# A change to a kernel

A Trainium2 kernel in Tile. Each change is traced through the code before it is run; then its result is given, and at the end why.

## The inputs

From the reference program:

~~~python
D_MODEL = 1024
BATCH = 1
SEQ = 256
DEPTH = 1
DEC_BATCH = 1
DEC_SEQ = 1024
PAST_LEN = 256
GRID_W = 64
MIX_WIDTH = D_MODEL
CONV_WIDTH = MIX_WIDTH // 2
SSD_WIDTH = MIX_WIDTH - CONV_WIDTH
SSD_HEAD_DIM = 64
SSD_HEADS = SSD_WIDTH // SSD_HEAD_DIM
SSD_GROUPS = 2
HEADS_PER_GROUP = SSD_HEADS // SSD_GROUPS
D_STATE = 128
CHUNK = 128
KSIZE = 3
D_FF = 2816
N_MOD = 6
EPS = 1e-6
SSD_CONV_CH = SSD_WIDTH + 2 * SSD_GROUPS * D_STATE
D_IN_PROJ = 3 * CONV_WIDTH + 2 * SSD_WIDTH + 2 * SSD_GROUPS * D_STATE + 2 * SSD_HEADS
kernel_name = "hybrid_shortconv_ssd_convffn_diffusion_step"
_drawn_inputs = setup_inputs
def setup_inputs(seed: int = 0) -> dict:
    key = jax.random.key(seed)
    ks = jax.random.split(key, 32)
    f32 = jnp.float32
    nrm = lambda k, shp, s: jax.random.normal(k, shp, f32) * s
    dt0 = jnp.exp(jax.random.uniform(ks[14], (DEPTH, 2, SSD_HEADS), f32, np.log(1e-3), np.log(1e-1)))
    return {
        "x_prompt": nrm(ks[0], (BATCH, SEQ, D_MODEL), 1.0),
        "x_sample": nrm(ks[1], (DEC_BATCH, DEC_SEQ, D_MODEL), 1.0),
        "state_ssd_fwd": nrm(ks[2], (DEC_BATCH, DEPTH, SSD_HEADS, SSD_HEAD_DIM, D_STATE), 0.5),
        "state_ssd_bwd": nrm(ks[3], (DEC_BATCH, DEPTH, SSD_HEADS, SSD_HEAD_DIM, D_STATE), 0.5),
        "c": nrm(ks[4], (DEC_BATCH, D_MODEL), 1.0),
        "c_ctx": nrm(ks[5], (D_MODEL,), 1.0),
        "g_norm1": 1.0 + nrm(ks[6], (DEPTH, D_MODEL), 0.02),
        "g_norm2": 1.0 + nrm(ks[7], (DEPTH, D_MODEL), 0.02),
        "w_ada": nrm(ks[8], (DEPTH, D_MODEL, N_MOD * D_MODEL), 0.5 * D_MODEL ** -0.5),
        "b_ada": nrm(ks[9], (DEPTH, N_MOD * D_MODEL), 0.02),
        "w_in": nrm(ks[10], (DEPTH, D_MODEL, D_IN_PROJ), D_MODEL ** -0.5),
        "w_conv_short": nrm(ks[11], (DEPTH, KSIZE, CONV_WIDTH), KSIZE ** -0.5),
        "w_conv_ssd": nrm(ks[12], (DEPTH, KSIZE, SSD_CONV_CH), KSIZE ** -0.5),
        "b_conv_ssd": nrm(ks[13], (DEPTH, SSD_CONV_CH), 0.02),
        "dt_bias": jnp.log(jnp.expm1(dt0)),
        "a_log": jnp.log(jax.random.uniform(ks[15], (DEPTH, 2, SSD_HEADS), f32, 1.0, 16.0)),
        "d_skip": 1.0 + nrm(ks[16], (DEPTH, SSD_HEADS), 0.1),
        "g_ssd_norm": 1.0 + nrm(ks[17], (DEPTH, SSD_WIDTH), 0.02),
        "w_out": nrm(ks[18], (DEPTH, MIX_WIDTH, D_MODEL), MIX_WIDTH ** -0.5),
        "w_up": nrm(ks[19], (DEPTH, D_MODEL, 2 * D_FF), D_MODEL ** -0.5),
        "w_ffn_conv": nrm(ks[20], (DEPTH, KSIZE, KSIZE, 2 * D_FF), KSIZE ** -1.0),
        "b_ffn_conv": nrm(ks[21], (DEPTH, 2 * D_FF), 0.02),
        "w_down": nrm(ks[22], (DEPTH, D_FF, D_MODEL), D_FF ** -0.5),
        "g_final": 1.0 + nrm(ks[23], (D_MODEL,), 0.02),
    }
def setup_inputs(seed=0):
    import zlib
    import numpy as np
    out = dict(_drawn_inputs(seed))
    spreads = {}
    factors = {'g_norm2': 8.0, 'd_skip': 3.871, 'g_ssd_norm': 8.0, 'b_ffn_conv': 8.0, 'g_final': 2.9}
    for name, (base, spread) in spreads.items():
        noise = np.random.default_rng([zlib.crc32(name.encode()), seed]).standard_normal(out[name].shape)
        drawn = base * np.exp(spread * noise) if base else spread * noise
        out[name] = __import__('jax').numpy.asarray(drawn.astype(out[name].dtype))
    for name, factor in factors.items():
        out[name] = (out[name] * factor).astype(out[name].dtype)
    return out
~~~

## The kernel

This version passes the check below. Parts that the changes do not touch are left out, as marked.

~~~python
import numpy as np
import concourse.bass as bass
import concourse.tile as tile
from concourse import mybir
F32 = mybir.dt.float32
F32R = mybir.dt.float32r
AF = mybir.ActivationFunctionType
ALU = mybir.AluOpType
PSUM = bass.MemoryType.PSUM
DRAM = bass.MemoryType.DRAM
P = 128
D = 1024
KT = D // P
TP, TS = 256, 1024
TT = TP + TS
L = 128
NH = 8
HD = 64
N_IN = 24
N_FF = 22
GW = 64
EPS = 1e-6
TA = TP + 7 * GW
TB = TT - TA
OA = TP + 6 * GW
OB = TT - OA
GROUPS = [4, 4, 4, 4, 3, 3]
N_LOOP = 2
N_BOUND = 4
_SM = [("g1", 8), ("g2", 8), ("gf", 8), ("wcs", 12), ("wcx", 24), ("bcx", 8), ("dsk", 4),
       ("gsd", 4), ("wff", 44 * 9), ("bff", 44), ("bada", 48), ("cc", 16)]
def _sm_offsets():
    out, o = {}, 0
    for n, w in _SM:
        out[n] = (o, o + w)
        o += w
    return out, o
SMO, SMW = _sm_offsets()
class Norm:
    pass
def body(nc, tc, A):
    cnt = [0]
    def T(pool, shape, tag, bufs, dt=F32):
        cnt[0] += 1
        return pool.tile(list(shape), dt, tag=tag, bufs=bufs, name=f"{tag}_{cnt[0]}")
    def open_pool(name, side="left", **kw):
        if "space" not in kw:
            kw["reuse_waits"] = "tile"
        g = tc.tile_pool(name=name, bufs=1, side=side, **kw)
        return g, g.__enter__()
    def close_pool(g):
        g.__exit__(None, None, None)
    act = nc.scalar.activation
    V = nc.vector
    dma = nc.sync.dma_start
    def tt(out, a, b, op, eng=None):
        (eng or V).tensor_tensor(out=out, in0=a, in1=b, op=op)
    def stt(out, a, s, b, op0, op1):
        V.scalar_tensor_tensor(out=out, in0=a, scalar=s, in1=b, op0=op0, op1=op1)
    def ts(out, a, s1, s2, op0, op1):
        V.tensor_scalar(out=out, in0=a, scalar1=s1, scalar2=s2, op0=op0, op1=op1)
    g_dr, dr = open_pool("dr", space=DRAM)
    g_con, con = open_pool("con")
    g_wst, wst = open_pool("wst")
    sm = T(con, [P, SMW], "sm", 1)
    wff0, wff1 = SMO["wff"]
    dma(sm[:, wff1:], A["sm"][:, wff1:])
    dma(sm[:, 0:wff0], A["sm"][:, 0:wff0])
    def smv(n):
        a, b = SMO[n]
        return sm[:, a:b]
# ... lines 72 to 85 left out
    V.memset(sc, 0.0)
    act(sc[:, :, 0:2], smv("cc").rearrange("p (k v) -> p k v", v=2), AF.Silu)
    mod = T(con, [P, 48, 2], "mod", 1)
    aff = T(con, [P, 2, KT, 2], "aff", 1)
# ... lines 90 to 96 left out
    def pacc():
        return T(ps, [P, 1024], "acc", 2)
    def pst():
        return T(ps, [P, 512], "yp", 1)
    def psa():
        return T(ps, [P, 512], "sa", 3)
    wn = [0]
    def wpair(shape=(P, KT, P)):
        wn[0] += 1
        if wx[0] is not None and wn[0] % 3 == 0:
            return [T(wx[0], shape, t, 1, F32R) for t in ("whx", "wlx")]
        return [T(wst, shape, t, 2, F32R) for t in ("whi", "wlo")]
    def wload(src, lo_eng, raw=None):
        if raw is None:
            raw = T(wst, [P, KT, P], "raw", 2)
        dma(raw, src)
        hi, lo = wpair()
        act(hi, raw, AF.Copy)
        tt(lo, raw, hi.bitcast(F32), ALU.subtract, lo_eng)
        return hi, lo
    def mm3(outs, wh, wl, n, ks=None):
        mms = []
        for k in ks or range(n):
            for o, rh, rl in outs:
                nc.tensor.matmul(o, wh[:, k, :], rh(k), start=k == 0, stop=False)
            for o, rh, rl in outs:
                nc.tensor.matmul(o, wh[:, k, :], rl(k), start=False, stop=False)
            for o, rh, rl in outs:
                mm = nc.tensor.matmul(o, wl[:, k, :], rh(k), start=False, stop=k == n - 1)
            mms.append(mm)
        return mms
    def ada(cc, wt):
        pt = [psa(), psa()]
        for k0 in (0, 4):
            ws = [wt() for _ in range(4)]
            for q, w in enumerate(ws):
                dma(w, A["w_ada"][(k0 + q) * P:(k0 + q + 1) * P, (cc - 2) * 1024:(cc - 1) * 1024])
            for i in range(2):
                for q in (3, 2, 1, 0):
# ... lines 136 to 144 left out
        for i, s in enumerate(ss):
            tp = psa()
            for b in range(4):
                mm = nc.tensor.transpose(tp[:, b * P:(b + 1) * P], s[:, b * P:(b + 1) * P], ident)
                if i == b == 0:
                    after(mm, mid_mm[0])
            b0 = cc * 8 + i * 4
            V.tensor_reduce(out=mod[:, b0:b0 + 4, :],
                            in_=tp.rearrange("p (b g v) -> p b v g", b=4, g=4)[:, :, 0:2, :],
# ... lines 154 to 156 left out
        yield
    def make_aff(i, blk, g):
        stt(aff[:, i], mod[:, blk * 8:(blk + 1) * 8, :], 1.0,
            smv(g).unsqueeze(2).broadcast_to([P, KT, 2]), ALU.add, ALU.mult)
    def col(blk, k, v):
        return mod[:, blk * 8 + k, v:v + 1]
    def after(a, b):
        tc.add_manual_dep(a.ins, b.ins.name, mybir.DependencyInfo(
            mybir.DependencyClass.NoSync, mybir.DependencyReason.DATA), reason="table order")
    def lnexp_table(prev):
        t = nc.scalar.preload_act_table_set("natural_log_exp_and_others")
        after(t, prev)
        return t
    def rstd(out, acc_ap, n, psf, width, prev, behind=None):
        tab = lnexp_table(prev)
        for a in range(0, n, 512):
            b = min(n, a + 512)
            pp = psf()
            mm = nc.tensor.matmul(pp[:, 0:b - a], ones, acc_ap[:, a:b], start=True, stop=True)
            if behind is not None:
                after(mm, behind)
            ln = act(out[:, a:b], pp[:, 0:b - a], AF.Ln, scale=1.0 / width, bias=epsc)
            after(ln, tab)
        return act(out, out, AF.Exp, scale=-0.5)
    xT = A["xT"]
    xp = [T(cv, [P, 4, TP], "xl", 2) for _ in range(2)]
    for q in range(2):
        dma(xp[q], xT[:, 4 * q:4 * q + 4, 0:TP])
    accp = T(cv, [P, 4, TP], "cv", 4)
    sqp = T(cv, [P, 4, TP], "cv", 4)
    act(accp, xp[0], AF.Square)
    act(sqp, xp[1], AF.Square)
# ... lines 189 to 191 left out
    for i in range(2):
        nc.tensor.matmul(pr_p[:, 0:TP], ones, accp[:, i], start=i == 0, stop=i == 1)
    xs = [T(nrm, [P, TS], "x", 8) for _ in range(KT)]
    pr_s = [psa(), psa()]
    for k in range(KT):
        dma(xs[k], xT[:, k, TP:TT])
        q = T(cv, [P, TS], "cv", 4)
        sq = act(q, xs[k], AF.Square)
        if k < 6 and k % 2 == 0:
            qe = q
            continue
# ... lines 203 to 206 left out
    tab = lnexp_table(sq)
    rp = T(cv, [P, TP], "cv", 4)
    rs = T(cv, [P, TS], "cv", 4)
    for r, a, b, src in ((rp, 0, TP, pr_p[:, 0:TP]), (rs, 0, 512, pr_s[0]), (rs, 512, TS, pr_s[1])):
        after(act(r[:, a:b], src, AF.Ln, scale=1.0 / D, bias=epsc), tab)
        act(r[:, a:b], r[:, a:b], AF.Exp, scale=-0.5)
    for q in range(2):
        tt(xp[q], xp[q], rp.unsqueeze(1).broadcast_to([P, 4, TP]), ALU.mult)
    wdt = T(sd, [P, 640], "toks", 1)[:, 0:KT * 32].rearrange("p (k r) -> p k r", r=32)
    dma(wdt, A["w_dt"])
    hp_hi = [T(sd, [P, 4, TP], "bc", 4, F32R) for _ in range(2)]
    hp_lo = [T(sd, [P, 4, TP], "bc", 4, F32R) for _ in range(2)]
    hs_hi, hs_lo = [], []
    modv = mod.rearrange("p (b k) v -> p b k v", k=KT)
# ... lines 221 to 241 left out
    def dtmm(pd, ks, h, n):
        for k in ks:
            q = 32 * (k % 4)
            for a in range(0, n, 512):
                b = min(n, a + 512)
                nc.tensor.matmul(pd[a // 512][q:q + 32, 0:b - a], wdt[:, k, :], h(k)[:, a:b],
                                 start=k < 4, stop=k >= 4, skip_group_check=True,
                                 tile_position=(0, q))
# ... lines 250 to 252 left out
    for k in range(KT):
# ... lines 254 to 261 left out
        tt(x, x, rs, ALU.mult)
        hi = T(hsp, [P, TS], "h", 16, F32R)
        act(hi, x, AF.Identity, scale=aff[:, 0, k, 1:2], bias=col(0, k, 1))
        ts(x, x, aff[:, 0, k, 1:2], col(0, k, 1), ALU.mult, ALU.add)
        lo = T(hsp, [P, TS], "h", 16, F32R)
        tt(lo, x, hi.bitcast(F32), ALU.subtract)
        hs_hi.append(hi)
        hs_lo.append(lo)
        if k == 0:
            pps = [[pp[:, 0:512], pp[:, 512:1024]] for pp in (pacc(), pacc())]
        for t, pp in enumerate(pps):
            for n, (wt, ht) in enumerate(((wh, hi), (wh, lo), (wl, hi))):
                for i in range(2):
                    nc.tensor.matmul(pp[i], wt[:, t, :], ht[:, i * 512:(i + 1) * 512],
                                     start=k == 0 and n == 0, stop=k == KT - 1 and n == 2)
        q, i = k // 4, k % 4
        act(hp_hi[q][:, i], xp[q][:, i], AF.Identity, scale=aff[:, 0, k, 0:1], bias=col(0, k, 0))
        ts(xp[q][:, i], xp[q][:, i], aff[:, 0, k, 0:1], col(0, k, 0), ALU.mult, ALU.add)
        if i == 3:
            dtmm(pd_s, range(k - 3, k + 1), lambda k: xs[k], TS)
            tt(hp_lo[q], xp[q], hp_hi[q].bitcast(F32), ALU.subtract, nc.gpsimd)
    class S:
        pass
    sets = []
    for name, t0, n, v in (("p", 0, TP, 0), ("s", TP, TS, 1)):
        s = S()
        s.name, s.t0, s.T, s.v, s.nc, s.n = name, t0, n, v, n // L, 0
# ... lines 289 to 292 left out
    SP, SS = sets
# ... lines 294 to 296 left out
    def proj(s, m, lo_eng):
        g = proj_halves(s, m, lo_eng)
        next(g)
        return next(g)
    def proj_halves(s, m, lo_eng):
        s.n += 1
        wh, wl = wload(A["w_in"][m], lo_eng, T(nrm, [P, KT, P], "x", 8) if s.name == "p" else None)
        pp = psa() if s.name == "p" and s.n <= 2 else pacc()
        outs = []
        for a, b in s.chunks:
            outs.append((pp[:, a:b], (lambda k, a=a, b=b: s.hi(k)[:, a:b]),
                         (lambda k, a=a, b=b: s.lo(k)[:, a:b])))
        ks = list(range(KT))
        for half in (ks[0:KT // 2], ks[KT // 2:]):
            ends = mm3(outs, wh, wl, KT, half)
            mid_mm[0] = ends[0]
            last_mm.append(ends[-1])
            yield pp[:, 0:s.T]
    def conv1d_sb(out, u, w, n):
        stt(out[:, 1:n], u[:, 0:n - 1], w[0], out[:, 1:n], ALU.mult, ALU.add)
        stt(out[:, 0:n - 1], u[:, 1:n], w[2], out[:, 0:n - 1], ALU.mult, ALU.add)
    def xbc(s, i, out, lo_eng):
        w = [smv("wcx")[:, i * 3 + t:i * 3 + t + 1] for t in range(3)]
        b = smv("bcx")[:, i:i + 1]
        if s.name == "s" and i < N_LOOP:
            u = pps[i]
            for c in range(2):
                act(out[:, c * 512:(c + 1) * 512], u[c], AF.Identity, scale=w[1], bias=b)
            stt(out[:, 1:513], u[0], w[0], out[:, 1:513], ALU.mult, ALU.add)
            stt(out[:, 513:TS], u[1][:, 0:511], w[0], out[:, 513:TS], ALU.mult, ALU.add)
            stt(out[:, 0:511], u[0][:, 1:512], w[2], out[:, 0:511], ALU.mult, ALU.add)
            stt(out[:, 511:TS - 1], u[1], w[2], out[:, 511:TS - 1], ALU.mult, ALU.add)
        else:
            pp = proj(s, 16 + i, lo_eng)
            act(out, pp, AF.Identity, scale=w[1], bias=b)
            conv1d_sb(out, pp, w, s.T)
    def zproj(s, j, lo_eng):
        for _ in zproj_halves(s, j, lo_eng):
            pass
    def zproj_halves(s, j, lo_eng):
        g = proj_halves(s, 12 + j, lo_eng)
        next(g)
        yield
        pp = next(g)
        z = T(cv, [P, s.T], "xl", 2)
        act(z, pp, AF.Copy)
        nc.scalar.dma_start(zd[j, :, s.t0:s.t0 + s.T], z)
        yield
    def outa(s, j, lo_eng):
# ... lines 346 to 359 left out
        v = T(cv, [P, n], "cv", 4)
        act(v, u, AF.Copy, scale=w[1])
        conv1d_sb(v, u, w, n)
        yield
# ... lines 364 to 368 left out
        hi = T(cv, [P, n], "xl", 2, F32R)
        act(hi, v, AF.Copy)
        lo = T(cv, [P, n], "xl", 2, F32R)
        tt(lo, v, hi.bitcast(F32), ALU.subtract)
        dma(oad[j, 0, :, s.t0:s.t0 + n], hi.bitcast(F32))
        dma(oad[j, 1, :, s.t0:s.t0 + n], lo.bitcast(F32))
        yield
    def dtcopy(s, pd):
        d4 = T(wst, [P, s.T], "raw", 2) if s.name == "s" else T(cv, [P, s.T], "cv", 4)
        for a, b in s.chunks:
            act(d4[:, a:b], pd[a // 512][:, 0:b - a], AF.Copy)
        return d4
    def dtstage(s, d4, behind):
        n = s.T
        v = T(cv, [40, n], "cv", 4)
        for a, b in s.chunks:
            p2 = psa()
            mm = nc.tensor.matmul(p2[0:40, 0:b - a], sel, d4[:, a:b], start=True, stop=True)
            if a == 0:
                after(mm, last_mm[-1])
            vi = act(v[:, a:b], p2[0:40, 0:b - a], AF.Identity, bias=rows[:, 1:2])
        tab = lnexp_table(vi)
        after(tab, behind)
# ... lines 392 to 398 left out
        stt(u, w, -1.0, u, ALU.add, ALU.subtract)
        act(w, lw, AF.Exp, scale=-1.0)
        tt(u, u, w, ALU.mult)
        tt(lw, lw, u, ALU.subtract)
# ... lines 403 to 454 left out
    def tok_major(s, c, want_raw, r0):
# ... lines 456 to 471 left out
        return btok, xd, xtok
    def state_step(s, c, st, btok, xd, r0, tag, behind):
        ad = psa()
        for g in range(2):
# ... lines 476 to 479 left out
        new = T(sw[0], [P, 512], tag, 3)
        if st is None:
            act(new, ad, AF.Copy)
        else:
            tt(new.rearrange("p (h q) -> p h q", q=HD), st.rearrange("p (h q) -> p h q", q=HD),
               s.dec[:, c, r0:r0 + 8].unsqueeze(2).broadcast_to([P, NH, HD]), ALU.mult)
            tt(new, ad, new, ALU.add)
        return new
    def ssd_pass1(s):
        st = [None]
        def copies(c):
            if c > 0 or s.name == "p":
                return tok_major(s, c, False, 32)
        def step(c, cp, behind):
            if st[0] is not None:
                dma(s.sbd[c], st[0])
            if cp is not None:
                st[0] = state_step(s, c, st[0], cp[0], cp[1], 32, "sb", behind)
            if c == 0 and s.name == "p":
                dma(A["o_stb"], st[0])
        if s.name == "s":
            st[0] = T(sw[0], [P, 512], "sb", 3)
            dma(st[0], A["st"][:, 1])
        return [(copies, step, c) for c in range(s.nc - 1, -1, -1)]
    def ssd_pass2(s, fill):
        sf = [None]
        if s.name == "s":
            sf[0] = T(sw[0], [P, 512], "sfw", 3)
            dma(sf[0], A["st"][:, 0])
        def front(c):
            cl = slice(c * L, (c + 1) * L)
            u = Norm()
            u.c, u.cl, u.sb = c, cl, None
            if not (s.name == "p" and c == s.nc - 1):
                u.sb = T(sw[0], [P, 512], "sb", 3)
                dma(u.sb, s.sbd[c])
# ... lines 516 to 521 left out
            def step(behind):
                if c < s.nc - 1 or s.name == "p":
                    sf[0] = state_step(s, c, sf[0], btok, xd, 0, "sfw", behind)
# ... lines 525 to 528 left out
        def load(i):
            if i < 2 * s.nc:
                csb = T(sw[0], [P, 8, L], "csb", 4)
                dma(csb, s.csd[i // 2, i % 2].rearrange("a h l -> (a h) l").unsqueeze(0)
                    .broadcast_to([P, 8, L]))
                csbs.append(csb)
        def prep(u, g):
# ... lines 536 to 539 left out
            for a in range(2):
                for h in range(4):
                    r = 32 * a + 4 * g + h
                    act(wm[:, a * 4 + h, :], wm[:, a * 4 + h, :], AF.Exp,
                        bias=s.tok[:, u.c, 0, r:r + 1])
            act(csb, csb, AF.Exp)
            tt(wm[:, 0:4, :], wm[:, 0:4, :], wm[:, 4:8, :], ALU.add)
# ... lines 547 to 550 left out
        def output(u, g, behind):
# ... lines 552 to 554 left out
            for hh in range(4):
# ... lines 556 to 562 left out
                for i, (lt, rr) in enumerate(mms):
                    mm = nc.tensor.matmul(o, lt[:, h * HD:(h + 1) * HD], rr, start=i == 0,
                                          stop=i == len(mms) - 1, tile_position=(0, 64 * (h % 2)))
                    if behind is not None and hh == i == 0:
                        after(mm, behind)
            for j in range(2 * g, 2 * g + 2):
# ... lines 569 to 572 left out
        u = front(0)
        us = [(u, 0), (u, 1)]
        for g in range(2):
            prep(u, g)
        u.step(last_mm[-1])
        for i in range(2 * s.nc):
            behind = fill(s, i)
            if i % 2 == 1 and i + 1 < 2 * s.nc:
                u.step(behind)
            output(*us[i], behind)
            load(i + 3)
            if i + 2 < 2 * s.nc:
                if i % 2 == 0:
                    u = front(i // 2 + 1)
                us.append((u, i % 2))
                prep(*us[-1])
        if s.name == "p":
            dma(A["o_stf"], sf[0])
    PV, PG = nc.vector, nc.gpsimd
    SP.hi = lambda k: hp_hi[k // 4][:, k % 4]
    SP.lo = lambda k: hp_lo[k // 4][:, k % 4]
    xall = T(xy, [P, 4, TP], "xp", 1)
    bcall = T(sd, [P, 4, TP], "bcp", 1)
    SP.X = [xall[:, i] for i in range(4)]
    bcp = [bcall[:, i] for i in range(4)]
    SP.B, SP.C = bcp[0:2], bcp[2:4]
    SS.hi = lambda k: hs_hi[k]
    SS.lo = lambda k: hs_lo[k]
    SS.X = [T(xy, [P, TS], "xs", 4) for _ in range(4)]
    d4_s = dtcopy(SS, pd_s)
    for i in range(N_LOOP):
        xbc(SS, i, SS.X[i], PG)
        act(SS.X[i], SS.X[i], AF.Silu)
    for i in range(8):
        xbc(SP, i, (SP.X + bcp)[i], PG if i % 3 else PV)
        if i == 5:
            pd_p = [psa()]
            dtmm(pd_p, range(KT), lambda k: xp[k // 4][:, k % 4], TP)
            d4_p = dtcopy(SP, pd_p)
    act(xall, xall, AF.Silu)
    silu = act(bcall, bcall, AF.Silu)
    for j in range(4):
        zproj(SP, j, PG if j % 2 else PV)
        if j == 0:
            dts = dtstage(SP, d4_p, silu)
    for j in range(4):
        for _ in outa(SP, j, PG):
            pass
        if j == 0:
            dttok(SP, *dts)
    dts = dtstage(SS, d4_s, silu)
    bcs = [T(sd, [P, TS], "bc", 4) for _ in range(4)]
    SS.B, SS.C = bcs[0:2], bcs[2:4]
    xbcs = SS.X + bcs
    def silu_s(i):
        after(act(xbcs[i], xbcs[i], AF.Silu), SS.last_exp)
    pend = None
    for i in range(N_LOOP, 7):
        xbc(SS, i, xbcs[i], PV)
        if pend is not None:
            next(pend)
# ... lines 634 to 640 left out
        if i < 6:
            pend = ada(i, lambda: T(nrm, [P, 1024], "x", 8))
            next(pend)
    make_aff(1, 4, "g2")
    wx[0] = None
    close_pool(g_nrm)
    g_sw, sw[0] = open_pool("sw")
    mask = sm[:, wff0:wff0 + 2 * L].rearrange("p (a l) -> p a l", a=2)
    dma(mask, A["cst"][:, 168:168 + 256].rearrange("p (a l) -> p a l", a=2))
    SP.mask = SS.mask = mask
    def fillers():
        for j in range(4):
            yield from zproj_halves(SS, j, PG)
        for j in range(4):
            yield from outa(SS, j, PG)
    filler = fillers()
    def fill(s, i):
        for _ in range(2 if s.name == "p" and i < 2 else 1):
            next(filler)
        return mid_mm[0]
    def pairs(scan):
        return [(step, c, copies(c)) for copies, step, c in scan]
    def steps(cps, behind):
        for (step, c, cp), b in zip(cps, behind):
            step(c, cp, b)
    cps = pairs(ssd_pass1(SP))
    xbc(SS, 7, xbcs[7], PV)
    silu_s(7)
    steps(cps, (mid_mm[0], last_mm[-1]))
    scan = ssd_pass1(SS)
    for i in range(0, len(scan), 2):
        cps = pairs(scan[i:i + 2])
        next(filler)
        steps(cps, (mid_mm[0], last_mm[-1]))
    ssd_pass2(SP, fill)
    ssd_pass2(SS, fill)
    for _ in filler:
        pass
    close_pool(g_sw)
    close_pool(g_sd)
    g_ya, ya = open_pool("ya")
    g_yb, yb = open_pool("yb")
    g_gt, gt_ = open_pool("gt")
    mya = [[T(ya, [P, TA], "ya", 8, F32R) for _ in range(2)] for _ in range(4)]
    myb = [[T(yb, [P, OB], "yb", 8, F32R) for _ in range(2)] for _ in range(4)]
    def gate(s, behind):
        n = s.T
        acc = T(gt_, [P, n], "gq", 3)
        for j in range(4):
            z = T(gt_, [P, n], "gz", 2)
            dma(z, zd[j, :, s.t0:s.t0 + n])
            act(z, z, AF.Silu)
            tt(s.X[j], s.X[j], z, ALU.mult)
            if j == 0:
                act(acc, s.X[j], AF.Square)
            else:
                q = T(gt_, [P, n], "gq", 3)
                sq = act(q, s.X[j], AF.Square)
                tt(acc, acc, q, ALU.add)
        r = T(gt_, [P, n], "gq", 3)
        rstd(r, acc, n, pst, 512, sq, behind)
        for j in range(4):
            y = s.X[j]
            stt(y, y, smv("gsd")[:, j:j + 1], r, ALU.mult, ALU.mult)
            parts = [(0, n, mya, s.t0)] if s.name == "p" else \
                [(0, TA - TP, mya, TP), (TA - TP, TS, myb, 0)]
            for a, b, dst, o in parts:
                hi = dst[j][0][:, o:o + b - a]
                act(hi, y[:, a:b], AF.Copy)
                tt(dst[j][1][:, o:o + b - a], y[:, a:b], hi.bitcast(F32), ALU.subtract)
    with tc.high_priority():
        gate(SP, last_mm[-5])
        gate(SS, last_mm[-3])
    close_pool(g_xy)
    close_pool(g_gt)
    close_pool(g_cv)
    close_pool(g_hs)
    close_pool(g_ps)
    g_ps, ps = open_pool("ps2", space=PSUM)
    g_oa, oa = open_pool("oa")
    g_x1, x1p = open_pool("x1")
    g_nt, nt = open_pool("nt")
    g_wx, wx[0] = open_pool("wx")
    g_ob, ob = open_pool("ob", side="right")
    moa = [[T(oa, [P, TA], "oa", 8, F32R) for _ in range(2)] for _ in range(4)]
    for j in range(4):
        for i in range(2):
            dma(moa[j][i].bitcast(F32), oad[j, i, :, 0:TA])
    x1 = [T(x1p, [P, TT], "x1", 8) for _ in range(KT)]
    for k in range(KT):
        dma(x1[k], xT[:, k, :])
    mob = [[T(ob, [P, TB], "ob", 8, F32R) for _ in range(2)] for _ in range(4)]
    for j in range(4):
        for i in range(2):
            dma(mob[j][i].bitcast(F32), oad[j, i, :, TA:TT])
    def pacc2():
        return T(ps, [P, 1024], "acc", 3)
    def pdn():
        return T(ps, [P, 512], "dn", 2)
    mixa = mya + moa
    mixb = myb + mob
    PARTS_A = [(0, 0, TP, 0), (512, TP, TA, 1)]
    PARTS_B = [(256, 0, 256, 1), (512, 256, TB, 1)]
    def wout(src, parts, t0):
        for m in range(KT):
            wh, wl = wload(A["w_out"][m], PV)
            pp = pacc2()
            outs = []
            for c, a, b, v in parts:
                outs.append((pp[:, c:c + b - a],
                             (lambda k, a=a, b=b: src[k][0][:, a:b]),
                             (lambda k, a=a, b=b: src[k][1][:, a:b])))
            mm3(outs, wh, wl, KT)
            for c, a, b, v in parts:
                xx = x1[m][:, t0 + a:t0 + b]
                stt(xx, pp[:, c:c + b - a], col(2, m, v), xx, ALU.mult, ALU.add)
    def stat_steps(t0, n, st):
        def step(k):
            x = x1[k][:, t0:t0 + n]
            if k == 0:
                st.acc = T(nt, [P, TA], "nacc", 1)[:, 0:n]
                act(st.acc, x, AF.Square)
            else:
                q = T(nt, [P, TA], "nq", 2)[:, 0:n]
                st.sq = act(q, x, AF.Square)
                tt(st.acc, st.acc, q, ALU.add)
        def fin():
            st.r = T(nt, [P, TA], "nr", 1)[:, 0:n]
            rstd(st.r, st.acc, n, pdn, D, st.sq)
        return [lambda k=k: step(k) for k in range(KT)] + [fin]
    def norm2_steps(t0, n, parts, alloc, done):
        st = Norm()
        def step(k):
            t = T(nt, [P, TA], "nq", 2)[:, 0:n]
            tt(t, x1[k][:, t0:t0 + n], st.r, ALU.mult)
            hi, lo = alloc(k, 0), alloc(k, 1)
            for c, a, b, v in parts:
                act(hi[:, a:b], t[:, a:b], AF.Identity, scale=aff[:, 1, k, v:v + 1], bias=col(3, k, v))
                ts(t[:, a:b], t[:, a:b], aff[:, 1, k, v:v + 1], col(3, k, v), ALU.mult, ALU.add)
            tt(lo, t, hi.bitcast(F32), ALU.subtract)
            done(k, hi, lo)
        return stat_steps(t0, n, st) + [lambda k=k: step(k) for k in range(KT)]
    wout(mixa, PARTS_A, 0)
    h2 = {}
    def alloc_a(k, i):
        return T(ya, [P, TA], "ya", 8, F32R) if k < 4 else T(oa, [P, TA], "oa", 8, F32R)
    for f in norm2_steps(0, TA, PARTS_A, alloc_a, lambda k, hi, lo: h2.__setitem__(k, (hi, lo))):
        f()
    wout(mixb, PARTS_B, TA)
    close_pool(g_ob)
    dma(sm[:, wff0:wff1], A["sm"][:, wff0:wff1])
    g_ff, ff = open_pool("ff")
    h2d = T(dr, [KT, 2, P, TB], "h2d", 1)
    ptd = T(dr, [2 * N_FF, P, 2 * GW], "ptd", 1)
    def norm2_b_steps():
        def alloc(k, i):
            return T(nt, [P, TB], "nh", 2, F32R)
        def done(k, hi, lo):
            dma(h2d[k, 0], hi.bitcast(F32))
            dma(h2d[k, 1], lo.bitcast(F32))
        return norm2_steps(TA, TB, [(0, 0, TB, 1)], alloc, done)
    def up(blk, m, h2s):
        wh, wl = wload(A["w_up"][m], PG)
        pp = pacc2()
        parts = PARTS_A if blk == 0 else PARTS_B
        outs = []
        for c, a, b, v in parts:
            outs.append((pp[:, c:c + b - a], (lambda k, a=a, b=b: h2s[k][0][:, a:b]),
                         (lambda k, a=a, b=b: h2s[k][1][:, a:b])))
        mm3(outs, wh, wl, KT)
        w = [smv("wff")[:, m * 9 + t:m * 9 + t + 1] for t in range(9)]
        bias = smv("bff")[:, m:m + 1]
        cc = T(ff, [P, 768], "cc", 4)
        def tap(o, u, t):
            stt(o, u, w[t], o, ALU.mult, ALU.add)
        if blk == 0:
            up_, op_ = pp[:, 0:TP], cc[:, 0:TP]
            act(op_, up_, AF.Identity, scale=w[4], bias=bias)
            u = pp[:, 512:960].rearrange("p (r c) -> p r c", c=GW)
            o = cc[:, TP:768].rearrange("p (r c) -> p r c", c=GW)
            act(o[:, 0:7], u, AF.Identity, scale=w[4], bias=bias)
            act(o[:, 7], u[:, 6], AF.Identity, scale=w[1], bias=bias)
            tap(o[:, 1:7], u[:, 0:6], 1)
            tap(o[:, 1:8, 1:], u[:, 0:7, :GW - 1], 0)
            tap(o[:, 1:8, :GW - 1], u[:, 0:7, 1:], 2)
            tap(o[:, 0:7, 1:], u[:, :, :GW - 1], 3)
            tap(o[:, 0:7, :GW - 1], u[:, :, 1:], 5)
            tap(o[:, 0:6, 1:], u[:, 1:7, :GW - 1], 6)
            tap(o[:, 0:6], u[:, 1:7], 7)
            tap(o[:, 0:6, :GW - 1], u[:, 1:7, 1:], 8)
            tap(op_[:, 1:], up_[:, :TP - 1], 3)
            tap(op_[:, :TP - 1], up_[:, 1:], 5)
            dma(ptd[m], cc[:, OA:768])
        else:
            u = pp[:, 256:832].rearrange("p (r c) -> p r c", c=GW)
            o = cc[:, 0:OB].rearrange("p (r c) -> p r c", c=GW)
            dma(cc[:, 0:2 * GW], ptd[m])
            act(o[:, 2:10], u[:, 1:9], AF.Identity, scale=w[4], bias=bias)
            tap(o[:, 1], u[:, 0], 4)
            tap(o[:, 2:10, 1:], u[:, 0:8, :GW - 1], 0)
            tap(o[:, 2:10], u[:, 0:8], 1)
            tap(o[:, 2:10, :GW - 1], u[:, 0:8, 1:], 2)
            tap(o[:, 1:10, 1:], u[:, :, :GW - 1], 3)
            tap(o[:, 1:10, :GW - 1], u[:, :, 1:], 5)
            tap(o[:, 0:9, 1:], u[:, :, :GW - 1], 6)
            tap(o[:, 0:9], u, 7)
            tap(o[:, 0:9, :GW - 1], u[:, :, 1:], 8)
        return cc
    NO = OA
    assert OA == OB == 640
    def up_pair(blk, gi, j, h2s, between):
        cg = up(blk, j, h2s)
        between()
        cu = up(blk, N_FF + j, h2s)
        g = cg[:, 0:NO]
        act(g, g, AF.Silu)
        tt(g, g, cu[:, 0:NO], ALU.mult, PG if blk == 1 and gi == 0 else PV)
        if gi % 2 == 0:
            hi, lo = [T(yb, [P, NO], "yb", 8, F32R) for _ in range(2)]
        else:
            hi, lo = [T(ff, [P, NO], "g2", 8, F32R) for _ in range(2)]
        act(hi, g, AF.Copy)
        tt(lo, g, hi.bitcast(F32), ALU.subtract, PG)
        return hi, lo
    DPARTS = [[(0, TP, 0), (TP, NO, 1)], [(0, 320, 1), (320, NO, 1)]]
    def down(blk, gi, gs, ms):
        nj = GROUPS[gi]
        j0 = sum(GROUPS[:gi])
        t0 = 0 if blk == 0 else OA
        for m in ms:
            raw = T(ff, [P, 4, P], "draw", 2)[:, 0:nj]
            off = (j0 * KT + m * nj) * P * P
            dma(raw, A["w_down"][off:off + nj * P * P].rearrange("(p j c) -> p j c", p=P, j=nj))
            wh = T(ff, [P, 4, P], "dhi", 2, F32R)[:, 0:nj]
            act(wh, raw, AF.Copy)
            wl = T(ff, [P, 4, P], "dlo", 2, F32R)[:, 0:nj]
            tt(wl, raw, wh.bitcast(F32), ALU.subtract, PG)
            for a, b, v in DPARTS[blk]:
                o = pdn()[:, 0:b - a]
                mm3([(o, (lambda k: gs[k][0][:, a:b]), (lambda k: gs[k][1][:, a:b]))], wh, wl, nj)
                xx = x1[m][:, t0 + a:t0 + b]
                stt(xx, o, col(5, m, v), xx, ALU.mult, ALU.add)
    def final_steps(t0, n):
        st = Norm()
        def step(k):
            t = T(nt, [P, TA], "nq", 2)[:, 0:n]
            stt(t, x1[k][:, t0:t0 + n], smv("gf")[:, k:k + 1], st.r, ALU.mult, ALU.mult)
            dma(A["o_y"][k, :, t0:t0 + n], t)
        return stat_steps(t0, n, st) + [lambda k=k: step(k) for k in range(KT)]
    def down_last(gi, gs):
        nj = GROUPS[gi]
        j0 = sum(GROUPS[:gi])
        assert 2 * nj <= KT
        ws = []
        for m in range(0, KT, 2):
            raw = T(wst, [P, KT, P], "raw", 2)
            for i in range(2):
                off = (j0 * KT + (m + i) * nj) * P * P
                dma(raw[:, i * nj:(i + 1) * nj],
                    A["w_down"][off:off + nj * P * P].rearrange("(p j c) -> p j c", p=P, j=nj))
            if m < 6:
                wh, wl = wpair()
                act(wh[:, 0:2 * nj], raw[:, 0:2 * nj], AF.Copy)
                tt(wl[:, 0:2 * nj], raw[:, 0:2 * nj], wh[:, 0:2 * nj].bitcast(F32), ALU.subtract, PG)
                ws += [(wh[:, i * nj:(i + 1) * nj], wl[:, i * nj:(i + 1) * nj]) for i in range(2)]
            else:
                for i in range(2):
                    r = raw[:, i * nj:(i + 1) * nj]
                    wh = T(ya, [P, nj, P], "ya", 8, F32R)
                    act(wh, r, AF.Copy)
                    wl = T(oa, [P, nj, P], "oa", 8, F32R)
                    tt(wl, r, wh.bitcast(F32), ALU.subtract, PG)
                    ws.append((wh, wl))
        for a, b in ((0, 384), (384, NO)):
            last = b == NO
            t0, n = OA + a, b - a
            qs, us = [], {}
            for m in range(KT):
                pp = pacc2()[:, 0:n]
                mm3([(pp, (lambda k: gs[k][0][:, a:b]), (lambda k: gs[k][1][:, a:b]))], *ws[m], nj)
                xx = x1[m][:, t0:t0 + n]
                stt(xx, pp, col(5, m, 1), xx, ALU.mult, ALU.add)
                q = T(oa, [P, TA], "oa", 8)[:, 0:n]
                sq = act(q, xx, AF.Square)
                if not last or m in (2, 6):
                    us[m] = T(ya, [P, TA], "ya", 8)[:, 0:n] if last else T(yb, [P, NO], "yb", 8)[:, 0:n]
                    act(us[m], xx, AF.Copy, scale=smv("gf")[:, m:m + 1])
                if m == 0 or m >= 6:
                    qs.append(q)
                else:
                    tt(qs[0], qs[0], q, ALU.add)
            tab = None if last else lnexp_table(sq)
            pr = pdn()[:, 0:n]
            for i, q in enumerate(qs):
                nc.tensor.matmul(pr, ones, q, start=i == 0, stop=i == len(qs) - 1)
            r = T(nt, [P, TA], "nr", 1)[:, 0:n]
            ln = act(r, pr, AF.Ln, scale=1.0 / D, bias=epsc)
            if tab is not None:
                after(ln, tab)
            act(r, r, AF.Exp, scale=-0.5)
            for k in range(KT):
                if k in us:
                    t = us[k]
                    tt(t, t, r, ALU.mult, PG)
                else:
                    t = T(yb, [P, NO], "yb", 8)[:, 0:n]
                    stt(t, x1[k][:, t0:t0 + n], smv("gf")[:, k:k + 1], r, ALU.mult, ALU.mult)
                (nc.scalar if last and k % 2 else nc.sync).dma_start(A["o_y"][k, :, t0:t0 + n], t)
    prev = None
    for blk in range(2):
        steps = norm2_b_steps() if blk == 0 else final_steps(0, OA)
        if blk == 0:
            hh = [h2[k] for k in range(KT)]
        else:
            hh = []
            for k in range(KT):
                pr = [T(ya, [P, TA], "ya", 8, F32R) if k < 4 else T(oa, [P, TA], "oa", 8, F32R)
                      for _ in range(2)]
                for i in range(2):
                    dma(pr[i][:, 0:TB].bitcast(F32), h2d[k, i])
                hh.append(pr)
        for gi, nj in enumerate(GROUPS):
            cur, j0 = [], sum(GROUPS[:gi])
            late = 4 if blk == 1 and gi == len(GROUPS) - 1 else 1
            left = list(range(0 if gi else N_BOUND, KT))
            def some(slot):
                if prev is not None:
                    todo = KT if gi else KT - N_BOUND
                    n = -((late - todo) * max(slot - 1, 0) // (2 * nj - 1))
                    if slot == 2 * nj:
                        n = todo
                    ms = [left.pop(0) for _ in range(n - (todo - len(left)))]
                    down(*((blk, gi - 1) if gi else (0, len(GROUPS) - 1)), prev, ms)
            for i in range(nj):
                cur.append(up_pair(blk, gi, j0 + i, hh, lambda: some(2 * i + 1)))
                some(2 * i + 2)
                if gi >= 1 and steps:
                    steps.pop(0)()
            prev = cur
        assert not steps
        if blk == 0:
            down(blk, len(GROUPS) - 1, prev, range(N_BOUND))
        else:
            down_last(len(GROUPS) - 1, prev)
    for g in (g_ff, g_wx, g_nt, g_x1, g_oa, g_yb, g_ya, g_wst, g_con, g_ps, g_dr):
        close_pool(g)
_OUT = [("o_y", (KT, P, TT)), ("o_stf", (P, 512)), ("o_stb", (P, 512))]
def _layout(inp):
    a = {k: np.ascontiguousarray(np.asarray(v)) for k, v in inp.items()}
    f = np.float32
    def chan(v):
        return v.reshape(-1, P).T
# ... lines 993 to 1011 left out
    sm = {
        "g1": chan(a["g_norm1"][0]), "g2": chan(a["g_norm2"][0]), "gf": chan(a["g_final"]),
        "wcs": a["w_conv_short"][0].reshape(3, 4, P).transpose(2, 1, 0).reshape(P, 12),
        "wcx": a["w_conv_ssd"][0].reshape(3, 8, P).transpose(2, 1, 0).reshape(P, 24),
# ... lines 1016 to 1019 left out
        "bff": chan(a["b_ffn_conv"][0]), "bada": chan(a["b_ada"][0]),
        "cc": np.stack([chan(a["c_ctx"]), chan(a["c"][0])], axis=2).reshape(P, 16),
    }
    out["sm"] = np.concatenate([sm[n] for n, _ in _SM], axis=1)
# ... lines 1024 to 1027 left out
    out["rows"] = rows
    out["st"] = np.stack([a[n][0, 0].transpose(2, 0, 1).reshape(P, 512)
                          for n in ("state_ssd_fwd", "state_ssd_bwd")], axis=1)
    cst = np.zeros((P, 128 + 40 + 256), f)
# ... lines 1032 to 1043 left out
def kernel(**inputs):
# ... lines 1045 to 1049 left out
    for n, v in lay.items():
        arrays[f"in_{n}"] = v
        A[n] = nc.dram_tensor(f"in_{n}", v.shape, mybir.dt.from_np(v.dtype), kind="ExternalInput").ap()
    for n, shape in _OUT:
        A[n] = nc.dram_tensor(f"out_{n}", shape, F32, kind="ExternalOutput").ap()
# ... lines 1055 to 1058 left out
    def state(v):
        return np.ascontiguousarray(v.reshape(P, NH, HD).transpose(1, 2, 0))[None, None]
    return (y[None, :TP], y[None, TP:], state(r["out_o_stf"]), state(r["out_o_stb"]))
~~~

## The check

Each version is built for the chip and then run in the instruction-level simulator with its race detector on. The run must end, and the outputs must be finite and agree with the reference within bounds. A version can fail by a data race, a semaphore race, a deadlock, NaN or inf, wrong values, a read of memory that it has not written, or a refusal by the build. The simulator fills memory that was never written with NaN and refuses most reads of bytes that still belong to an earlier tile. Tile gives a tile its slot at its first write; tiles of one tag take their slots in the order in which the code first writes them, while other ready work may be reordered; a deadlock over slots is found when the kernel is built.

## Change 1, to the kernel above

~~~diff
--- before.py
+++ after.py
@@ -20,9 +20,11 @@
 N_FF = 22
 GW = 64
 EPS = 1e-6
-TA = TP + 7 * GW
+RA = 8
+RB = TS // GW - RA
+TA = TP + RA * GW
 TB = TT - TA
-OA = TP + 6 * GW
+OA = TA - GW
 OB = TT - OA
 GROUPS = [4, 4, 4, 4, 3, 3]
 N_LOOP = 2
@@ -682,7 +684,7 @@
     g_yb, yb = open_pool("yb")
     g_gt, gt_ = open_pool("gt")
     mya = [[T(ya, [P, TA], "ya", 8, F32R) for _ in range(2)] for _ in range(4)]
-    myb = [[T(yb, [P, OB], "yb", 8, F32R) for _ in range(2)] for _ in range(4)]
+    myb = [[T(yb, [P, OA], "yb", 8, F32R) for _ in range(2)] for _ in range(4)]
     def gate(s, behind):
         n = s.T
         acc = T(gt_, [P, n], "gq", 3)
@@ -740,7 +742,7 @@
     mixa = mya + moa
     mixb = myb + mob
     PARTS_A = [(0, 0, TP, 0), (512, TP, TA, 1)]
-    PARTS_B = [(256, 0, 256, 1), (512, 256, TB, 1)]
+    PARTS_B = [(0, 0, TB, 1)]
     def wout(src, parts, t0):
         for m in range(KT):
             wh, wl = wload(A["w_out"][m], PV)
@@ -765,7 +767,7 @@
                 st.sq = act(q, x, AF.Square)
                 tt(st.acc, st.acc, q, ALU.add)
         def fin():
-            st.r = T(nt, [P, TA], "nr", 1)[:, 0:n]
+            st.r = st.acc
             rstd(st.r, st.acc, n, pdn, D, st.sq)
         return [lambda k=k: step(k) for k in range(KT)] + [fin]
     def norm2_steps(t0, n, parts, alloc, done):
@@ -810,59 +812,56 @@
         mm3(outs, wh, wl, KT)
         w = [smv("wff")[:, m * 9 + t:m * 9 + t + 1] for t in range(9)]
         bias = smv("bff")[:, m:m + 1]
-        cc = T(ff, [P, 768], "cc", 4)
+        cc = T(ff, [P, TA + GW], "cc", 4)
         def tap(o, u, t):
             stt(o, u, w[t], o, ALU.mult, ALU.add)
         if blk == 0:
             up_, op_ = pp[:, 0:TP], cc[:, 0:TP]
             act(op_, up_, AF.Identity, scale=w[4], bias=bias)
-            u = pp[:, 512:960].rearrange("p (r c) -> p r c", c=GW)
-            o = cc[:, TP:768].rearrange("p (r c) -> p r c", c=GW)
-            act(o[:, 0:7], u, AF.Identity, scale=w[4], bias=bias)
-            act(o[:, 7], u[:, 6], AF.Identity, scale=w[1], bias=bias)
-            tap(o[:, 1:7], u[:, 0:6], 1)
-            tap(o[:, 1:8, 1:], u[:, 0:7, :GW - 1], 0)
-            tap(o[:, 1:8, :GW - 1], u[:, 0:7, 1:], 2)
-            tap(o[:, 0:7, 1:], u[:, :, :GW - 1], 3)
-            tap(o[:, 0:7, :GW - 1], u[:, :, 1:], 5)
-            tap(o[:, 0:6, 1:], u[:, 1:7, :GW - 1], 6)
-            tap(o[:, 0:6], u[:, 1:7], 7)
-            tap(o[:, 0:6, :GW - 1], u[:, 1:7, 1:], 8)
+            u = pp[:, 512:1024].rearrange("p (r c) -> p r c", c=GW)
+            o = cc[:, TP:].rearrange("p (r c) -> p r c", c=GW)
+            act(o[:, 0:RA], u, AF.Identity, scale=w[4], bias=bias)
+            act(o[:, RA], u[:, RA - 1], AF.Identity, scale=w[1], bias=bias)
+            tap(o[:, 1:RA], u[:, 0:RA - 1], 1)
+            tap(o[:, 1:, 1:], u[:, :, :GW - 1], 0)
+            tap(o[:, 1:, :GW - 1], u[:, :, 1:], 2)
+            tap(o[:, 0:RA, 1:], u[:, :, :GW - 1], 3)
+            tap(o[:, 0:RA, :GW - 1], u[:, :, 1:], 5)
+            tap(o[:, 0:RA - 1, 1:], u[:, 1:, :GW - 1], 6)
+            tap(o[:, 0:RA - 1], u[:, 1:], 7)
+            tap(o[:, 0:RA - 1, :GW - 1], u[:, 1:, 1:], 8)
             tap(op_[:, 1:], up_[:, :TP - 1], 3)
             tap(op_[:, :TP - 1], up_[:, 1:], 5)
-            dma(ptd[m], cc[:, OA:768])
+            dma(ptd[m], cc[:, OA:])
         else:
-            u = pp[:, 256:832].rearrange("p (r c) -> p r c", c=GW)
+            u = pp[:, 0:TB].rearrange("p (r c) -> p r c", c=GW)
             o = cc[:, 0:OB].rearrange("p (r c) -> p r c", c=GW)
             dma(cc[:, 0:2 * GW], ptd[m])
-            act(o[:, 2:10], u[:, 1:9], AF.Identity, scale=w[4], bias=bias)
+            act(o[:, 2:], u[:, 1:], AF.Identity, scale=w[4], bias=bias)
             tap(o[:, 1], u[:, 0], 4)
-            tap(o[:, 2:10, 1:], u[:, 0:8, :GW - 1], 0)
-            tap(o[:, 2:10], u[:, 0:8], 1)
-            tap(o[:, 2:10, :GW - 1], u[:, 0:8, 1:], 2)
-            tap(o[:, 1:10, 1:], u[:, :, :GW - 1], 3)
-            tap(o[:, 1:10, :GW - 1], u[:, :, 1:], 5)
-            tap(o[:, 0:9, 1:], u[:, :, :GW - 1], 6)
-            tap(o[:, 0:9], u, 7)
-            tap(o[:, 0:9, :GW - 1], u[:, :, 1:], 8)
+            tap(o[:, 2:, 1:], u[:, 0:RB - 1, :GW - 1], 0)
+            tap(o[:, 2:], u[:, 0:RB - 1], 1)
+            tap(o[:, 2:, :GW - 1], u[:, 0:RB - 1, 1:], 2)
+            tap(o[:, 1:, 1:], u[:, :, :GW - 1], 3)
+            tap(o[:, 1:, :GW - 1], u[:, :, 1:], 5)
+            tap(o[:, 0:RB, 1:], u[:, :, :GW - 1], 6)
+            tap(o[:, 0:RB], u, 7)
+            tap(o[:, 0:RB, :GW - 1], u[:, :, 1:], 8)
         return cc
-    NO = OA
-    assert OA == OB == 640
     def up_pair(blk, gi, j, h2s, between):
         cg = up(blk, j, h2s)
         between()
         cu = up(blk, N_FF + j, h2s)
-        g = cg[:, 0:NO]
+        n = OB if blk else OA
+        g = cg[:, 0:n]
         act(g, g, AF.Silu)
-        tt(g, g, cu[:, 0:NO], ALU.mult, PG if blk == 1 and gi == 0 else PV)
-        if gi % 2 == 0:
-            hi, lo = [T(yb, [P, NO], "yb", 8, F32R) for _ in range(2)]
-        else:
-            hi, lo = [T(ff, [P, NO], "g2", 8, F32R) for _ in range(2)]
+        tt(g, g, cu[:, 0:n], ALU.mult, PG if blk == 1 and gi == 0 else PV)
+        pool, tag = (ff, "g2") if gi % 2 else (yb, "yb")
+        hi, lo = [T(pool, [P, OA], tag, 8, F32R)[:, 0:n] for _ in range(2)]
         act(hi, g, AF.Copy)
         tt(lo, g, hi.bitcast(F32), ALU.subtract, PG)
         return hi, lo
-    DPARTS = [[(0, TP, 0), (TP, NO, 1)], [(0, 320, 1), (320, NO, 1)]]
+    DPARTS = [[(0, TP, 0), (TP, OA, 1)], [(0, OB // 2, 1), (OB // 2, OB, 1)]]
     def down(blk, gi, gs, ms):
         nj = GROUPS[gi]
         j0 = sum(GROUPS[:gi])
@@ -911,8 +910,8 @@
                     wl = T(oa, [P, nj, P], "oa", 8, F32R)
                     tt(wl, r, wh.bitcast(F32), ALU.subtract, PG)
                     ws.append((wh, wl))
-        for a, b in ((0, 384), (384, NO)):
-            last = b == NO
+        for a, b in ((0, OB - 256), (OB - 256, OB)):
+            last = b == OB
             t0, n = OA + a, b - a
             qs, us = [], {}
             for m in range(KT):
@@ -923,7 +922,7 @@
                 q = T(oa, [P, TA], "oa", 8)[:, 0:n]
                 sq = act(q, xx, AF.Square)
                 if not last or m in (2, 6):
-                    us[m] = T(ya, [P, TA], "ya", 8)[:, 0:n] if last else T(yb, [P, NO], "yb", 8)[:, 0:n]
+                    us[m] = T(ya, [P, TA], "ya", 8)[:, 0:n] if last else T(yb, [P, OA], "yb", 8)[:, 0:n]
                     act(us[m], xx, AF.Copy, scale=smv("gf")[:, m:m + 1])
                 if m == 0 or m >= 6:
                     qs.append(q)
@@ -933,7 +932,7 @@
             pr = pdn()[:, 0:n]
             for i, q in enumerate(qs):
                 nc.tensor.matmul(pr, ones, q, start=i == 0, stop=i == len(qs) - 1)
-            r = T(nt, [P, TA], "nr", 1)[:, 0:n]
+            r = T(nt, [P, TA], "nacc", 1)[:, 0:n]
             ln = act(r, pr, AF.Ln, scale=1.0 / D, bias=epsc)
             if tab is not None:
                 after(ln, tab)
@@ -943,7 +942,7 @@
                     t = us[k]
                     tt(t, t, r, ALU.mult, PG)
                 else:
-                    t = T(yb, [P, NO], "yb", 8)[:, 0:n]
+                    t = T(yb, [P, OA], "yb", 8)[:, 0:n]
                     stt(t, x1[k][:, t0:t0 + n], smv("gf")[:, k:k + 1], r, ALU.mult, ALU.mult)
                 (nc.scalar if last and k % 2 else nc.sync).dma_start(A["o_y"][k, :, t0:t0 + n], t)
     prev = None
~~~

### Trace

1. Hunks in order.
 - Constants: RA=8, RB=1024/64-8=8, TA=768 (was 704), TB=512 (576), OA=704 (640), OB=576 (640).
 - `myb`, tag "yb": width OA.
 - PARTS_B: one part, PSUM columns 0:512.
 - `fin`: `st.r = st.acc`, tag "nr" gone.
 - `up`: `cc` 832 wide, row ranges by RA/RB, PSUM views 512:1024 and 0:512.
 - `up_pair`: width n per block, tiles of OA sliced.
 - DPARTS: cut at 256/704 and 288/576.
 - `down_last`: column parts 0:320 and 320:576, "yb" width OA, `r` under tag "nacc".

2. Do all users of the split agree? In `gate`, sample parts become (0, 512, mya, 256) and (512, 1024, myb, 0). The first writes mya 256:768, inside TA=768; the second writes 512 columns of a 704-wide myb. `wout` on PARTS_B reads 0:512 of `mixb`, exactly what was written. `moa` loads oad 0:768 and `mob` 768:1280, 512 wide like its tile. `xx` in block B is x1 768:1280. The shape of oad is in left-out lines, but the read range 0:TT is unchanged. Every column of mixb read has a writer.

3. PSUM placement. `pacc2` is 1024 fp32, two banks. PARTS_A gives outputs 0:256 in the first bank and 512:1024 in the second, 512 columns being exactly one bank. PARTS_B gives 0:512, one bank. In `mm3`, `start=k == 0` is therefore issued once per bank per group, so no second open group has its written bits cleared. `down` uses a 512-wide tile: block 0 parts of 256 and 448, block 1 of 288 and 288. `down_last` uses 320 and 256. None crosses a bank. The tags still total 3*2+2=8 banks.

4. Convolution, block 0. u has rows 0..7 (512 columns); `cc[:, TP:]` is 832-256=576, nine rows. `o[:, 0:RA]` takes w4 from eight rows. `o[:, RA]` takes w1 from u[7] plus bias, its first write. Tap 1 then covers rows 1..7 from 0..6. Taps 0 and 2 cover rows 1..8 from all eight rows. Taps 3 and 5 cover 0..7. Taps 6, 7, 8 cover 0..6 from u[1:8]. Row 4 gets u[3], u[4], u[5]: nine taps. Row 7 lacks only row 8, and row 8 holds only the contribution of row 7. `cc[:, OA:]` is columns 704:832, 128 wide, rows 7 and 8, matching `ptd`'s 2*GW.

5. Convolution, block 1. u is image rows 8..15; o is rows 7..15, nine rows in 576 columns, so o[j+1] is the centre of u[j]. ptd fills o[0:2], with bias already added. `o[:, 2:]` and `u[:, 1:]` are both seven rows. Tap 4 adds u[0] to o[1]. Taps 0, 1, 2 use o[2:] with u[0:7]; taps 3 and 5 use o[1:] with u[0:8]; taps 6, 7, 8 use o[0:8] with u[0:8]. Row 7 (o[0]) receives u[0] at taps 6..8, the part missing in step 4. Row 15 (o[8]) receives taps 0..5 only, as the image edge demands. All initial writes precede the accumulations, so the arithmetic agrees.

6. Does the output split agree? Block 0 completes 256+7*64=704 tokens, OA. Block 1 produces 576 from token 704, `t0 = OA`. `up_pair` writes slices 0:704 or 0:576 of "yb" and "g2", and `down` reads up to the same bounds. `down_last` covers x1 704:1024 and 1024:1280; `final_steps(0, OA)` covers 0:704. Together they cover all 1280 outputs. No remaining printed use of NO exists.

7. Does `down` of block 0 disturb norm2 of block B? It writes x1 0:704; norm2_b reads 768:1280. Disjoint. h2d writes and reloads are both TB=512 wide, and `up` reads 0:512 of the reloaded tiles.

8. Is in-place `rstd` safe? With n=768: the first matmul reads acc 0:512, then Ln writes out 0:512 from its PSUM result, so the write follows the read by data. The second matmul reads acc 512:768, which that Ln leaves alone. Ln writes it, then one Exp covers both. Final uses chunks 512 and 192; norm2_b one chunk of 512. The reduction therefore always consumes raw sums. Tile derives the read and write edges from accesses, so no new pair is unordered.

9. Can "nacc", one slot, block for ever? First writes in code order: norm2_a, norm2_b, final, then two `r` tiles in `down_last`. Each previous holder's last reader is a multiply in an earlier step. Norm2_b begins only after norm2_a's list has run; 17 steps fit the 18 opportunities at gi>=1 (4+4+4+3+3), so final finishes before `down_last`. The second `r` waits for the first pass's multiplies on VectorE and GpSimd, all earlier in code. The manual edges also point backwards: `tab` follows `sq`, Ln follows `tab`. No cycle forms.

10. Space, feed-forward phase, bytes per partition. wst 24576; ya 8*3072=24576; yb 8*2816=22528; oa 24576; x1 40960; nt 3*3072+2*2048=13312; wx 8192; ff: cc 13312, g2 22528, draw/dhi/dlo 12288, together 48128. Sum 206848. `con` adds at least sm 580*4=2320, mod 384, aff 128: 209680. The Trainium skill puts the usable part at about 208 KiB, leaving about 3,200 for the constants in left-out lines. Those printed by use are `ones`, 512 as a 128-column matrix, `ident` 512, `sel` 40*4=160, and small `epsc` and `rows`; `sc` has an undisplayed width, 1024 if it has 32 columns per k. That gives near 211900, about 1 KiB short of the limit. Printed lines do not show an overflow, but the margin is thin and not fully provable.

11. Gate phase: wst 24576, "h" 65536, cv 24576, xy 20480, ya 24576, yb 22528, gt 20480 sum to 202752; with about 5 KiB of con near 207900. It fits, with the same unseen remainder. The wout phase with ob 16384 holds 175104 plus con.

12. Operand legality: GpSimd touches only g, cu, hi, lo in SBUF. `hi.bitcast` on a slice is a form `gate` also uses. VectorE taps read one PSUM operand each. Nothing illegal appears.

13. Weighing: indices, banks, halo rows and slot reuse all close. The riskiest new access is `rstd` writing over its own input, closed because Ln of each chunk depends on the matmul that read that chunk. The largest doubt is the space total, where removal of "nr" frees 3072 bytes and appears to keep the sum below the limit. The forecast is a pass, with a build refusal for space as the main alternative.

Verdict before the run: it passes the check (chance of passing: 82 in 100).

### Result

The version passed the check. It also gave the right result on a Trainium2 chip.

## Why change 1 passed

A near version was refused by the build:

~~~text
ValueError: Not enough space for pool "ff" with 47 kb per partition, max_allocated=0 in MemoryType.SB. There was 44.8125 kb per partition left
  Pool allocated at kernel.py:52
  line 1055, in kernel: body(nc, tc, A)
  line 985, in body: close_pool(g)
  line 54, in close_pool: g.__exit__(None, None, None)
~~~

From that version to this one:

~~~diff
--- before.py
+++ after.py
@@ -768,5 +768,5 @@
                 tt(st.acc, st.acc, q, ALU.add)
         def fin():
-            st.r = T(nt, [P, TA], "nr", 1)[:, 0:n]
+            st.r = st.acc
             rstd(st.r, st.acc, n, pdn, D, st.sq)
         return [lambda k=k: step(k) for k in range(KT)] + [fin]
@@ -933,5 +933,5 @@
             for i, q in enumerate(qs):
                 nc.tensor.matmul(pr, ones, q, start=i == 0, stop=i == len(qs) - 1)
-            r = T(nt, [P, TA], "nr", 1)[:, 0:n]
+            r = T(nt, [P, TA], "nacc", 1)[:, 0:n]
             ln = act(r, pr, AF.Ln, scale=1.0 / D, bias=epsc)
             if tab is not None:
~~~

The change could most easily have broken on SBUF space in the feed-forward phase. OA at 704 and `cc` at TA + GW = 832 columns make "ff" 13312 ("cc") + 22528 ("g2") + 12288 ("draw", "dhi", "dlo") = 48128 bytes, exactly the 47 kb in the message.

The near version kept tag "nr" in "nt", one slot of 768*4 = 3072 bytes. Only 44.8125 kb, 45888 bytes, were left: 2240 too few. With `st.r = st.acc`, and `r` taken under "nacc", that slot goes. 48960 bytes are then left, 832 more than "ff" needs. The deciding rule comes from the message: a pool must fit what the open pools leave.

The freed slot is paid for by in-place work and one shared slot, and both hold. In `rstd` each Ln overwrites only the chunk whose matmul has already read it, because Ln takes that matmul's PSUM result; the Exp follows. Holders of "nacc" come one after another in code order: 17 final steps fit 18 places before `down_last`. The halo rows also agree: block 0 stores columns 704:832 in `ptd`, and block 1 adds its taps onto them.

The trace in hindsight. The forecast was right. Step 10 decided it, with step 8 for the in-place input. Its estimate "near 211900" left about 1 KiB; the near version's message gives 832 bytes. That settles the open space doubt, which had rested on left-out constants and a guessed width of `sc`.

Step 9 is false in "the first pass's multiplies on VectorE and GpSimd": `if not last` fills `us` for all eight m, so all eight first-pass multiplies go to GpSimd; no cycle follows either way.

Step 12 is false in "GpSimd touches only g, cu, hi, lo": `tt(t, t, r, ALU.mult, PG)` also reads the moved `r`, and `wl` is made on it in `down`; all are SBUF, so legal.

The other sums and row counts hold on recount.

To carry over. When a change widens tiles in a nearly full phase, add up every open pool in bytes, and if a tag is removed to make room, check that its replacement buffer is read before it is overwritten and that the shared slot's earlier holders finish first.
